# A change to a kernel

A Trainium2 kernel in raw Bass. Each change is traced through the code before it is run; then its result is given, and at the end why.

## The inputs

From the reference program:

~~~python
D_MODEL = 1024
BATCH = 1
SEQ = 512
DEPTH = 1
N_META = 16
BLOCK = 128
LEAD = BLOCK
FOX_HD = 64
FOX_HEADS = D_MODEL // FOX_HD
FOX_W = FOX_HEADS * FOX_HD
RET_HEADS = 4
RET_DK = D_MODEL // (2 * RET_HEADS)
RET_DV = 2 * RET_DK
RET_QK = RET_HEADS * RET_DK
RET_V = RET_HEADS * RET_DV
D_FF = ((8 * D_MODEL // 3 + 127) // 128) * 128
IN_SIZES = (FOX_W, FOX_W, FOX_W, FOX_HEADS, RET_QK, RET_QK, RET_V, RET_V, D_MODEL, D_MODEL)
N_IN = sum(IN_SIZES)
IN_SPLITS = [int(s) for s in np.cumsum(IN_SIZES)[:-1]]
EPS = 1e-6
GN_EPS = 1e-5
ROPE_BASE = 10000.0
FORGET_BIAS_INIT = 3.0
NEG = -1e30
_first_inputs = first_inputs
_narrow_inputs = first_inputs
CHUNK = 64
EPS_2 = 1e-5
N_BRANCH = 2
GMLP_BLOCK = 128
GMLP_WIDTH = 1024
GMLP_GROUPS = 8
GMLP_GDIM = GMLP_WIDTH // GMLP_GROUPS
SSM_INNER = 2 * D_MODEL
SSM_HEAD_DIM = 64
SSM_HEADS = SSM_INNER // SSM_HEAD_DIM
SSM_GROUPS = 4
SSM_HPG = SSM_HEADS // SSM_GROUPS
SSM_STATE = 128
SSM_CONV = 4
SSM_CHUNK = CHUNK
def setup_inputs(seed=0):
    out = dict(first_inputs(seed))
    for name, value in second_inputs(seed + 1).items():
        if name != "x":
            out[name + "_2"] = value
    for name, value in third_inputs(seed + 2).items():
        if name != "x":
            out[name + "_3"] = value
    return out
def setup_inputs(seed=0):
    import zlib
    import numpy as np
    out = dict(_drawn_inputs(seed))
    spreads = {}
    factors = {}
    for name, (base, spread) in spreads.items():
        noise = np.random.default_rng([zlib.crc32(name.encode()), seed]).standard_normal(out[name].shape)
        drawn = base * np.exp(spread * noise) if base else spread * noise
        out[name] = jnp.asarray(drawn.astype(out[name].dtype))
    for name, factor in factors.items():
        out[name] = (out[name] * factor).astype(out[name].dtype)
    return out
~~~

## The kernel

This version passes the check below. Parts that the changes do not touch are left out, as marked.

~~~python
from contextlib import ExitStack
import numpy as np
import concourse.bass as bass
from concourse import mybir
F32 = mybir.dt.float32
ALU = mybir.AluOpType
ACT = mybir.ActivationFunctionType
AX = mybir.AxisListType
P = 128
T = 512
META = 16
TM = T + META
HALF = TM // 2
NT = T // P
# ... lines 15 to 55 left out
    def wait(self, n=None):
        self.eng.wait_ge(*self.sem(self.n if n is None else n))
# ... lines 58 to 128 left out
        self.ps = ctx.enter_context(nc.psum_tensor("psum", [P, 8 * T], F32))
        self.ident, self.ones, self.head_ones, self.causal = (self.sb(ctx, name, P) for name in ("identity", "ones", "head_ones", "causal_mask"))
# ... lines 131 to 137 left out
    def bank(self, b, width=T, rows=P, at=0):
        return self.ps[0:rows, b * T + at:b * T + at + width]
    def wide(self, b, width, rows=P):
        return self.bank(b, rows=rows) if width == T else self.ps[0:rows, b * T:(b + 2) * T].rearrange("p (h n) -> p h n", n=T)[:, :, 0:HALF]
# ... lines 142 to 146 left out
    def __init__(self, K, X, U, gain, eps, made, width=T, bank=6):
        self.K, self.X, self.U, self.gain, self.eps, self.made, self.width, self.first_bank = K, X, U, gain, eps, made, width, bank
# ... lines 149 to 155 left out
        self.scaled = take(KD)
# ... lines 157 to 174 left out
        act.activation(self.u(c), self.x(c), ACT.Copy, scale=self.gain(c)).then_inc(self.unscaled.h, 1)
# ... lines 176 to 195 left out
        K, own = self.K, self.K.own_act.of(act)
        r = self.r() if self.width == T else split(self.r())
        act.wait_ge(*self.summed(1))
        own(act.activation(r, K.wide(self.first_bank, self.width), ACT.Ln, scale=1.0 / D, bias=K.eps[self.eps][:, :]))
        own.wait()
        act.activation(r, r, ACT.Exp, scale=-0.5).then_inc(self.rooted.h, 1)
# ... lines 202 to 206 left out
        self.squared, self.added, self.summed, self.rooted, self.scaled = take(KD), take(KD - 3), take(1), take(1), take(KD)
# ... lines 208 to 214 left out
        act.activation(self.u(c), self.x(c), ACT.Copy, scale=self.gain(c)).then_inc(self.unscaled.h, 1)
# ... lines 216 to 244 left out
        self.squared, self.added, self.summed, self.rooted, self.scaled = take(KD), take(KD - 3), take(2), take(3), take(KD)
# ... lines 246 to 251 left out
        K = self.K
# ... lines 253 to 259 left out
        act.activation(self.second_square(c), self.x(c), ACT.Square, scale=self.gain(c)).then_inc(self.squared.h, 1)
        if c == 0:
            act.wait_ge(*self.gained(1))
        act.activation(self.u(c), self.x(c), ACT.Copy, scale=self.K.gains[:, c:c + 1]).then_inc(self.unscaled.h, 1)
# ... lines 264 to 283 left out
        K, own, r, second = self.K, self.K.own_act.of(act), self.first_r, self.second_r
        act.wait_ge(*self.summed(1))
        own(act.activation(r, K.bank(6), ACT.Ln, scale=1.0 / D, bias=K.eps[self.eps][:, :]))
        own.wait()
        act.activation(second, r, ACT.Exp, scale=-1.0).then_inc(self.rooted.h, 1)
        act.wait_ge(*self.rooted(1))
        act.activation(r, r, ACT.Exp, scale=-0.5).then_inc(self.rooted.h, 1)
        act.wait_ge(*self.weighed(1))
        own(act.activation(second, second, ACT.Ln, scale=1.0 / D, bias=K.eps[self.second_eps][:, :]))
        own.wait()
        act.activation(second, second, ACT.Exp, scale=-0.5).then_inc(self.rooted.h, 1)
    def scale_dve(self, dve, done):
        K, own, first, second = self.K, self.K.own_dve.of(dve), self.first_r, self.second_r
# ... lines 297 to 309 left out
    def __init__(self, K, X, U, up, down, norm, width=T, conv=None, out=None):
        self.K, self.X, self.U, self.up, self.down, self.norm, self.width, self.conv, self.out = K, X, U, up, down, norm, width, conv, out
# ... lines 312 to 316 left out
        self.one, self.three, self.five, self.copied = (take(self.jobs) for _ in range(4))
# ... lines 318 to 348 left out
        K = self.K
# ... lines 350 to 366 left out
        K, own = self.K, self.K.own_pool.of(pool)
# ... lines 368 to 382 left out
        own = self.K.own_pool.of(pool)
# ... lines 384 to 406 left out
        K, norm, up = self.K, self.norm, self.up
# ... lines 408 to 425 left out
        K, up = self.K, plan is self.up
# ... lines 427 to 546 left out
        K, norm = self.K, self.norm
# ... lines 548 to 575 left out
        own = self.K.own_dve.of(dve)
# ... lines 577 to 591 left out
        K, own = self.K, self.K.own_dve.of(dve)
# ... lines 593 to 600 left out
        before = [own(dve.tensor_scalar(acc[ct], raw[ct], weight[ct][0], vector(K, name_b)(channel[ct]), ALU.mult, ALU.add))
                  for ct in range(2)]
# ... lines 603 to 617 left out
        own, at, up = self.K.own_dve.of(dve), 2 * c * TM, self.up.groups
# ... lines 619 to 633 left out
class Arena:
# ... lines 635 to 643 left out
    def blocks(self, at, count, stride, width, rows=slice(0, P)):
        flat = self.buf[rows, at - at % stride:at - at % stride + count * stride]
        return flat.rearrange("p (x n) -> p x n", n=stride)[:, :, at % stride:at % stride + width]
    def strided(self, at, *dims, rows=slice(0, P)):
        return bass.AP(self.buf, rows.start * self.width + at, [[self.width, rows.stop - rows.start]] + [list(n) for n in dims])
# ... lines 649 to 652 left out
def same(ap, count):
    return ap.unsqueeze(1).to_broadcast([ap.shape[0], count, ap.shape[1]])
# ... lines 655 to 696 left out
    def __init__(self, K, plans, banks, sums_at, parts_at, made=None, after=None, by_token=()):
        self.K, self.banks, self.sums_at, self.parts_at, self.made = K, banks, sums_at, parts_at, made
        self.after, self.by_token = after, by_token
# ... lines 700 to 703 left out
        self.one, self.copied, self.three, self.read_three, self.five, self.read_five = (take(n) for _ in range(6))
# ... lines 705 to 717 left out
    def bank(self, x):
        return by(self.K.bank(self.banks[x]), self.H)
# ... lines 720 to 728 left out
        K, own = self.K, self.K.own_pool.of(pool)
# ... lines 730 to 747 left out
        K, own = self.K, self.K.own_pool.of(pool)
# ... lines 749 to 795 left out
        K = self.K
# ... lines 797 to 847 left out
        own = self.K.own_dve.of(dve)
# ... lines 849 to 864 left out
        own, p = self.K.own_dve.of(dve), self.parts_at
# ... lines 866 to 881 left out
        own, first, H = self.K.own_dve.of(dve), tile * TM, self.H
# ... lines 883 to 896 left out
RET_HEADS = 4
RET_DK = 128
RET_DV = 256
PAIR_UNITS = 2 * NT
# ... lines 901 to 905 left out
JOB = 28
RET_SIDE = len(LATE) * JOB // (4 * RET_HEADS)
class FirstMixer:
    def __init__(self, K, d, tables, X, U, plans, scratch, norm):
        self.K, self.d, self.tables, self.X, self.U, self.plans, self.scratch, self.norm = K, d, tables, X, U, plans, scratch, norm
# ... lines 911 to 926 left out
        A = self.A = Arena(self.K.work, WORK)
# ... lines 928 to 938 left out
        self.meta_min, self.total = A.put(2 * PAIR_UNITS), A.put(2 * PAIR_UNITS)
# ... lines 940 to 946 left out
        self.kz, self.qx, self.st = self.L, self.L + T, self.L + 2 * T
# ... lines 948 to 957 left out
        K = self.K
# ... lines 959 to 970 left out
        A, S, tb = self.A, self.s, self.tables
# ... lines 972 to 978 left out
        A, S, tb = self.A, self.s, self.tables
# ... lines 980 to 1018 left out
        A, S, U = self.A, self.s, self.U
# ... lines 1020 to 1040 left out
        own, side, outs = self.K.own_pool.of(pool), self.side, self.outs
# ... lines 1042 to 1074 left out
        A, S = self.A, self.s
# ... lines 1076 to 1082 left out
        S = self.s
# ... lines 1084 to 1094 left out
        for _ in side:
# ... lines 1096 to 1099 left out
        K, plan = self.K, self.plans["fox_f"]
# ... lines 1101 to 1111 left out
        K, A, S = self.K, self.A, self.s
# ... lines 1113 to 1115 left out
        pe.matmul(K.bank(2, rows=NSA_HEADS), A(self.bucket, NSA_HEADS, rows), A(self.hot + part * T, T, rows), start=True, stop=True)\
          .then_inc(S["line_made"].h, 1)
    def bias_line_dve(self, dve, part):
        K, A, S = self.K, self.A, self.s
# ... lines 1120 to 1122 left out
        K, A, S = self.K, self.A, self.s
# ... lines 1124 to 1137 left out
        K, S, U, plan = self.K, self.s, self.U, self.plans["fox_k"]
# ... lines 1139 to 1160 left out
        K, S = self.K, self.s
# ... lines 1162 to 1168 left out
        K, A, S = self.K, self.A, self.s
# ... lines 1170 to 1175 left out
        S = self.s
# ... lines 1177 to 1183 left out
        for at, _ in enumerate(self.early.job_pe(pe, j, self.u_early, ready if j == 0 else lambda pe, m, p: None)):
# ... lines 1185 to 1195 left out
        K, A, S, plan = self.K, self.A, self.s, self.plans["fox_v"]
# ... lines 1197 to 1212 left out
    def units(self):
        return [(p, h, i) for p in range(FOX_PAIRS) for i in reversed(range(NT)) for h in range(2)]
# ... lines 1215 to 1219 left out
    def attention_pe(self, pe, side):
        K, A, S = self.K, self.A, self.s
        units = self.units()
# ... lines 1223 to 1266 left out
    def scores_pe(self, pe, s):
        K, A, S = self.K, self.A, self.s
        p, _, i = self.units()[s]
# ... lines 1270 to 1280 left out
        K, A, S = self.K, self.A, self.s
# ... lines 1282 to 1300 left out
    def turn_y_pe(self, pe, p):
        K, A, S = self.K, self.A, self.s
        pe.wait_ge(*S["tails"](p + 1))
        pe.wait_ge(*S["meta_copied"](p + 1))
        for t in range(NT):
            last = pe.transpose(K.bank(5, P, P, t * P), A(self.q + p * T + t * P, P), K.ident[:, :])
        last.then_inc(S["y_turned"].h, 1)
# ... lines 1308 to 1535 left out
    def attention_act(self, act):
        K, A, S = self.K, self.A, self.s
        units = self.units()
# ... lines 1539 to 1715 left out
    def attention_dve(self, dve, own):
        K, A, S = self.K, self.A, self.s
        units = self.units()
# ... lines 1719 to 1726 left out
        for s in range(n + 8):
            p, rel = s // PAIR_UNITS, s % PAIR_UNITS
            if s < n:
                _, h, i = units[s]
# ... lines 1731 to 1776 left out
    def total_dve(self, dve, own, p):
        A, S = self.A, self.s
        total = A(self.total + (p % 2) * PAIR_UNITS, PAIR_UNITS)
# ... lines 1780 to 1787 left out
    def tail_dve(self, dve, p):
        A, S = self.A, self.s
        dve.wait_ge(*S["weighed_all"](p + 1))
        dve.tensor_tensor(by(A(self.q + p * T, T), 64), by(self.pair_bank(p), 64),
                          spread(A(self.total + (p % 2) * PAIR_UNITS, PAIR_UNITS), 64), ALU.mult).then_inc(S["tails"].h, 1)
# ... lines 1793 to 1807 left out
    def retention_dve(self, dve, own):
# ... lines 1809 to 1812 left out
        R = [A(self.R + c * RET_DV, RET_DV) for c in range(NT)]
        for h in range(RET_HEADS):
# ... lines 1815 to 1821 left out
            for c in range(1, NT):
                own.wait()
                step = dve.scalar_tensor_tensor(out=R[c], in0=R[c - 1], scalar=A(self.zeta + RET_HEADS + h, 1),
# ... lines 1825 to 1910 left out
TILE = 16
class SecondMixer:
# ... lines 1913 to 2007 left out
    def spread_line(self, sp, j):
# ... lines 2009 to 2012 left out
        sp.dma_start(self.A(self.ab + (j % 2) * 2 * T, 2 * T), rows).then_inc(S["ab1" if j % 2 else "ab0"].h, 16)
# ... lines 2014 to 2028 left out
    def tile_pe(self, pe, place):
# ... lines 2030 to 2037 left out
        for kt in range(KD):
            if place == 0:
                pe.wait_ge(*self.norm.scaled(kt + 1))
# ... lines 2041 to 2063 left out
    def gmlp_first_pe(self, pe, m, p):
        if m in (1, 2, 5) and p == 0:
            pe.wait_ge(*self.was_read(len(self.tiles) - 3 + (1, 2, 5).index(m)))
# ... lines 2067 to 2074 left out
    def share(self, slot):
        total = (len(self.tiles) - self.first["xs"] - 2) * TILE + (len(self.gmlp.jobs) + 1) * JOB
# ... lines 2077 to 2137 left out
    def side_ready_pe(self, pe, name, m, p):
# ... lines 2139 to 2144 left out
        elif name == "w_proj_b":
            if m == 1:
                pe.wait_ge(*S["scaled"](2 * p + 2))
# ... lines 2148 to 2166 left out
    def group_pe(self, pe, g):
# ... lines 2168 to 2174 left out
        else:
            pe.wait_ge(*S["copied"](g - 1))
# ... lines 2177 to 2182 left out
    def turn_pe(self, pe, j):
# ... lines 2184 to 2187 left out
        else:
            pe.wait_ge(*S["copied"](SSM_GROUPS))
# ... lines 2190 to 2240 left out
    def gpsimd(self, pool):
# ... lines 2242 to 2245 left out
        pool.wait_ge(*self.norm.scaled(KD))
# ... lines 2247 to 2270 left out
        for n in range(2, len(D.slots)):
# ... lines 2272 to 2280 left out
            if 0 <= g < SSM_GROUPS:
                pool.wait_ge(*self.plans["w_proj_a"].done(3))
                pool.wait_ge(*S["scaled"](16))
# ... lines 2284 to 2304 left out
    def weight_pool(self, pool, j):
# ... lines 2306 to 2310 left out
        pool.tensor_tensor(seg, seg, same(A(self.cbm + (j // 4) * T, T), 2), ALU.mult).then_inc(S["weighted"].h, 1)
    def scalar(self, act):
# ... lines 2313 to 2327 left out
        for g in range(SSM_GROUPS):
# ... lines 2329 to 2331 left out
            act.activation(A(self.bt + g * T, T), K.bank(self.group_banks(g)[0]), ACT.Copy).then_inc(S["copied"].h, 1)
# ... lines 2333 to 2411 left out
    def decays_act(self, act, j):
# ... lines 2413 to 2416 left out
        act.activation(A(self.ab + at, 2 * T), A(self.ab + at, 2 * T), ACT.Exp).then_inc(S["aged_raw"].h, 1)
# ... lines 2418 to 2456 left out
    def group_root_act(self, act, own, g):
# ... lines 2458 to 2460 left out
        if g > 1:
            act.wait_ge(*S["scaled"](4 * (g - 1)))
# ... lines 2463 to 2612 left out
    def convolve_dve(self, dve, own, place):
# ... lines 2614 to 2619 left out
        for n in range(1, 4):
            own.wait()
            step = dve.scalar_tensor_tensor(out=acc[:, n:T], in0=bank[:, 0:T - n], scalar=tap[n], in1=acc[:, n:T], op0=ALU.mult, op1=ALU.add)
            if n < 3:
                own(step)
            else:
                step.then_inc(*self.read(place))
# ... lines 2627 to 2652 left out
    def aged_dve(self, dve, j):
# ... lines 2654 to 2656 left out
        dve.tensor_tensor(ce, ce, same(A(self.ct + (j // 4) * T, T), 2), ALU.mult).then_inc(S["aged"].h, 1)
# ... lines 2658 to 2681 left out
    def normalize_dve(self, dve, own, g):
        A, S = self.A, self.s
        vn = by(A(self.vn + (g % 2) * T, T), P)
# ... lines 2685 to 2690 left out
        dve.tensor_tensor(vn, vn, self.every_block(self.bias, g), ALU.add).then_inc(S["normed"].h, 1)
# ... lines 2692 to 2701 left out
    def scale_dve(self, dve, j):
# ... lines 2703 to 2705 left out
        for t in range(2 * j - 12, 2 * j - 10):
# ... lines 2707 to 2709 left out
            dve.scalar_tensor_tensor(out=y, in0=y, scalar=self.V("ssm_norm_w_2")(t), in1=A(self.r[g % 2], T), op0=ALU.mult, op1=ALU.mult)\
               .then_inc(S["scaled"].h, 1)
NSA_HEADS = 8
# ... lines 2713 to 2716 left out
CW = 32
# ... lines 2718 to 2723 left out
GATE_W = 3 * NSA_HEADS
RWKV_IN = 14
RWKV_TILES = 4
CHUNK = 64
CHUNKS = T // CHUNK
BLOCKS = 2 * NT
# ... lines 2730 to 2732 left out
class ThirdMixer:
# ... lines 2734 to 2780 left out
    def take_signals(self):
        K = self.K
        self.s = {name: K.sems.take(n) for name, n in dict(
            const_a=16 * 4, const_b=16 * 6, bias_landed=16 * P // LINES, lora_landed=16 * 2, scan_landed=16,
# ... lines 2785 to 2791 left out
            scored=64, scaled=64, probs=64, turned=64, copied=64, weighed=64, tails=8, y_turned=4, y_copied=4,
            c_scored=4, c_biased=4, c_probs=4, c_turned=4, c_copied=4, c_weighed=4, c_tail=4).items()}
# ... lines 2794 to 2800 stand in the diff
            mean=4, squared=4, var=4, inverse=4, lifted=4, logged=2, gate=4, gate_copied=4,
            scaled=4, shifted=4, out=4, out_even=4).items()}
        self.made = K.sems.take(KD)
    def early_sync(self, sp):
        A, S, d, tb = self.A, self.s, self.d, self.tables
        sp.wait_ge(*self.norm.made(KD))
        sp.dma_start(by(A(self.gw, KD * GATE_W), GATE_W),
                       d["w_in_3"][0].rearrange("(k p) n -> p k n", p=P)[:, :, 1280:1280 + GATE_W]).then_inc(S["const_a"].h, 16)
# ... lines 2809 to 2820 left out
    def sync(self, sp):
# ... lines 2822 to 2828 left out
        sp.wait_ge(*S["tails"](8))
        sp.dma_start(A(self.masks, 8 * HEAD), tb["chunk_masks"]).then_inc(S["scan_landed"].h, 16)
        sp.wait_ge(*Z["qt_ready"](4))
        sp.wait_ge(*Z["mt_copied"](4))
        sp.dma_start(A(self.g2, T), d["g2_3"][0]).then_inc(Z["g2_landed"].h, 16)
# ... lines 2834 to 2836 left out
    def gpsimd(self, pool):
# ... lines 2838 to 2856 left out
        for t in range(RWKV_TILES):
            bonus = A(self.bonus + t * T, T)
            pool.wait_ge(*S["bonus_copied"](t + 1))
            pool.wait_ge(*S["rw_ready"](RWKV_ORDER.index(8 + t) + 1))
# ... lines 2861 to 2913 left out
    def nsa_in_pe(self, pe):
# ... lines 2915 to 2926 left out
        for k in range(1, 3):
            plan.wait_full(pe, k)
            for t in range(NT):
                for kt in range(KD):
                    if k == 1 and t == 0:
                        pe.wait_ge(*self.norm.scaled(kt + 1))
# ... lines 2933 to 3032 left out
    def units(self):
        return [(i, jj, j, g, br) for i in range(NT) for jj in range(2) for j in (2 * jj, 2 * jj + 1)
                for g in range(NSA_GROUPS) for br in range(2)]
    def attention_pe(self, pe):
        K, A, S = self.K, self.A, self.s
        units = self.units()
# ... lines 3039 to 3043 left out
        for s in range(n + 3):
            if s < n:
                i, _, j, g, br = units[s]
                pe.wait_ge(*(S["scaled"](s - 1) if s > 1 else S["lora_read"](4)))
                pe.matmul(K.bank(s % 2, (i + 1) * P), A(self.q + j * T + i * P, P), A(self.ks + (2 * g + br) * T, (i + 1) * P),
                          start=True, stop=True).then_inc(S["scored"].h, 1)
            if 2 <= s < n + 2:
# ... lines 3051 to 3053 left out
                if u > 1:
                    pe.wait_ge(*S["copied"](u - 1))
                for t in range(i + 1):
                    last = pe.transpose(K.bank(2 + u % 2, P, P, t * P), A(self.L + (u % 3) * T + t * P, P), K.ident[:, :])
                last.then_inc(S["turned"].h, 1)
            if s >= 3:
                u = s - 3
                i, _, j, g, br = units[u]
                group = u // 8
                pe.wait_ge(*S["copied"](u + 1))
                if u % 8 == 0:
                    pe.wait_ge(*(S["tails"](group - 1) if group > 1 else S["rw_ready"](14)))
                wide = HEAD if u % 8 == 7 else P
                for t in range(i + 1):
                    last = pe.matmul(K.bank(4 + group % 2, wide, P, (u % 8) * HEAD), A(self.pt + (u % 2) * T + t * P, P),
# ... lines 3069 to 3079 stand in the diff
        if part == 0:
            pe.wait_ge(*(S["c_tail"](x) if x else S["rw_ready"](14)))
            for j in range(4):
                last = pe.matmul(K.bank(6, 2 * CW, P, j * 2 * CW), A(self.q + j * T + i * P, P), A(self.kc, 2 * CW), start=True, stop=True)
            last.then_inc(S["c_scored"].h, 1)
        elif part == 1:
            pe.wait_ge(*S["c_probs"](x + 1))
            for g in range(NSA_GROUPS):
                last = pe.transpose(K.bank(6, P, P, (2 + g) * P), A(self.lc + g * P, P), K.ident[:, :])
            last.then_inc(S["c_turned"].h, 1)
        else:
            pe.wait_ge(*S["c_copied"](x + 1))
            for g in range(NSA_GROUPS):
                last = pe.matmul(K.bank(6, 256, P, g * 256), A(self.ptc + g * P, P), A(self.vbd + g * 256, 256), start=True, stop=True)
            last.then_inc(S["c_weighed"].h, 1)
    def turn_y_pe(self, pe, x):
        K, A, S = self.K, self.A, self.s
        pe.wait_ge(*S["tails"](2 * x + 2))
        pe.wait_ge(*(S["y_copied"](x) if x else S["kk_rooted"](4)))
        for f in range(NT):
            last = pe.transpose(K.bank(7, P, P, f * P), A(self.yacc + x * T + f * P, P), K.ident[:, :])
        last.then_inc(S["y_turned"].h, 1)
    def scalar(self, act):
# ... lines 3103 to 3116 left out
        for br in range(2):
            for b in range(2):
# ... lines 3119 to 3123 left out
                act.activation(A.blocks(self.vv + at, 2, 2 * P, P), bank[:, :, P:2 * P], ACT.Copy).then_inc(S["kv_copied"].h, 1)
# ... lines 3125 to 3129 left out
        act.activation(A(self.gates, NT * GATE_W), K.bank(2, NT * GATE_W), ACT.Sigmoid).then_inc(S["gates_read"].h, 1)
# ... lines 3131 to 3204 left out
    def square_kk_act(self, act, t):
        S, f = self.s, self.feature_buffers(t)
        act.wait_ge(*S["rw_ready"](RWKV_ORDER.index(4 + t) + 1))
# ... lines 3208 to 3228 left out
    def attention_act(self, act):
        K, A, S = self.K, self.A, self.s
        units = self.units()
        n = len(units)
        for s in range(n + 2):
            if s >= 2:
# ... lines 3235 to 3239 left out
                act.activation(A(self.pt + (u % 2) * T, (i + 1) * P), K.bank(2 + u % 2, (i + 1) * P), ACT.Copy).then_inc(S["copied"].h, 1)
            if s < n:
                i = units[s][0]
                Ls = A(self.L + (s % 3) * T, (i + 1) * P)
                act.wait_ge(*S["scaled"](s + 1))
                act.activation(Ls, Ls, ACT.Exp, scale=-1.0, bias=A(self.stat_min + s, 1), accum_out=A(self.stat_sum + s, 1))\
                    .then_inc(S["probs"].h, 1)
            step, x = s % 16, s // 16
            if s < n and step == 5:
                act.wait_ge(*S["c_biased"](x + 1))
                seen = by(A(self.lc, 8 * CW), CW)[:, :, 0:8 * x + 7]
                act.activation(seen, seen, ACT.Exp, scale=-SCALE).then_inc(S["c_probs"].h, 1)
            if s < n and step == 8:
                act.wait_ge(*S["c_turned"](x + 1))
# ... lines 3254 to 3260 stand in the diff
        act.activation(A.blocks(self.mixed + x * P, NT, T, P), by(K.bank(7), P), ACT.Copy).then_inc(S["y_copied"].h, 1)
    def vector(self, dve):
# ... lines 3263 to 3346 left out
    def scale_compressed_dve(self, dve, own):
# ... lines 3348 to 3353 left out
        dve.tensor_scalar(by(twice, HEAD), same(x, 2), ms, None, ALU.mult).then_inc(S["kc_scaled"].h, 1)
# ... lines 3355 to 3388 left out
    def attention_dve(self, dve, own):
        K, A, S = self.K, self.A, self.s
        units = self.units()
        n = len(units)
        dve.wait_ge(*S["bias_landed"](16 * P // LINES))
        dve.wait_ge(*S["features"](4))
        for s in range(n + 3):
            if s < n:
                i, _, j, g, br = units[s]
# ... lines 3398 to 3401 left out
                dve.tensor_tensor_reduce(out=A(self.L + (s % 3) * T, w), in0=K.bank(s % 2, w),
                                         in1=A(self.bias + (g * 4 + j) * BIAS_W + (3 - i) * P, w), scale=SCALE, scalar=BIG,
                                         op0=ALU.add, op1=ALU.min, accum_out=A(self.stat_min + s, 1)).then_inc(S["scaled"].h, 1)
# ... lines 3405 to 3414 stand in the diff
        lc = by(A(self.lc, 8 * CW), CW)[:, :, 0:seen]
        low = A(self.cmp_stat, 8)
# ... lines 3417 to 3422 left out
        own(dve.tensor_tensor(lc.rearrange("p (g j) n -> p g j n", g=NSA_GROUPS), scores,
                              bias.rearrange("p (g j) n -> p g j n", g=NSA_GROUPS), ALU.add))
        own.wait()
# ... lines 3426 to 3432 stand in the diff
        dve.wait_ge(*S["c_probs"](x + 1))
        own(dve.tensor_reduce(total, by(A(self.lc, 8 * CW), CW)[:, :, 0:8 * x + 7], AX.X, ALU.add))
        own.wait()
# ... lines 3436 to 3443 stand in the diff
        K, A, S = self.K, self.A, self.s
        i, jj, _, _, _ = self.units()[group * 8]
        scale = A(self.tail, 8)
        dve.wait_ge(*S["weighed"](group * 8 + 8))
        own(dve.reciprocal(scale, A(self.stat_sum + group * 8, 8)))
        own.wait()
        gate = A(self.gates + i * GATE_W, GATE_W).rearrange("p (g j b) -> p j g b", g=NSA_GROUPS, b=3)[:, 2 * jj:2 * jj + 2, :, 1:3]
        scale4 = scale.rearrange("p (j g b) -> p j g b", g=NSA_GROUPS, b=2)
        own(dve.tensor_tensor(scale4, scale4, gate, ALU.mult))
# ... lines 3453 to 3460 stand in the diff
        dve.wait_ge(*S["c_tail"](i + 1))
        y = A(self.yacc + i * T, T).rearrange("p (g j n) -> p j g n", g=NSA_GROUPS, n=HEAD)[:, 2 * jj:2 * jj + 2]
        last = dve.tensor_tensor(y, y, out.rearrange("p (j g b n) -> p j g b n", j=2, g=2, b=2)[:, :, :, 0, :], ALU.add)
        last.then_inc(S["tails"].h, 1)
    def blk(self, at, t, x, stride, rows, width=CHUNK):
        return self.A(at + t * BLOCKS * stride + x * stride, width, rows)
    def pairs(self):
        return [(h, c, e) for c in range(NT) for h, e in ((0, 0), (1, 1), (0, 1), (1, 0))]
    def scan_pool(self, pool):
# ... lines 3470 to 3473 left out
        for t in range(RWKV_TILES):
            ends = spread(A(self.ends + t * CHUNKS, CHUNKS), CHUNK)
            if t > 1:
# ... lines 3477 to 3487 stand in the diff
        return bass.AP(self.K.ps, first * T + at, [[8 * T, P], [(second - first) * T, 2], [CHUNK, NT], [1, CHUNK]])
    def heads(self, at, t):
        return self.A.strided(at + t * T, (NT * CHUNK, 2), (CHUNK, NT), (1, CHUNK))
    def masks_of(self, i):
        return self.A(self.masks + i * HEAD, HEAD).unsqueeze(1).unsqueeze(1).to_broadcast([P, 2, NT, HEAD])
# ... lines 3493 to 3499 left out
    def scan_pe(self, pe):
        K, A, S, Z = self.K, self.A, self.s, self.z
        N = range(RWKV_TILES)
        first = [3 * (t % 2) for t in N]
        S_, INV, ST = self.si, self.si + CHUNK, self.st
# ... lines 3505 to 3509 left out
            return lambda x, e: self.blk(ST, t, x, CHUNK, half(e))
        def at_both(t):
# ... lines 3512 to 3533 stand in the diff
                    last = pe.transpose(K.bank(b + 2, P, P, c * P),
                                        A(self.ar + t * T + c * P, P), K.ident[:, :])
                last.then_inc(Z["bca_turned"].h, 1)
# ... lines 3537 to 3542 stand in the diff
                                     A(self.r + t * T + n * CHUNK, CHUNK, half(h)), self.both_of(t, n, h),
                                     start=True, stop=True, skip_group_check=True)
# ... lines 3545 to 3548 left out
                last.then_inc(Z["scb"].h, 1)
            for t in both:
                b = 4 * (t % 2)
                pe.wait_ge(*Z["scb_masked"](t + 1))
# ... lines 3553 to 3557 left out
                last.then_inc(Z["scc"].h, 1)
# ... lines 3559 to 3565 stand in the diff
            self.product_pe(pe, t, b, at_st(t), at_s(t))
            self.product_pe(pe, t, b + 1, at_s(t), at_st(t)).then_inc(Z["l1"].h, 1)
            pe.wait_ge(*Z["v_copied"](4))
            self.product_pe(pe, t, b + 2, lambda x, e: self.blk(self.ar, t, x, CHUNK, half(e)),
                            lambda x, e: A(self.vn + t * T + (x % NT) * P + (x // NT) * CHUNK, CHUNK, half(e))).then_inc(Z["w0"].h, 1)
        for t in N:
            b = first[t]
            pe.wait_ge(*Z["l1_copied"](t + 1))
            pe.wait_ge(*Z["inv1"](t + 1))
# ... lines 3575 to 3601 left out
        for t in N:
            b = first[t]
            pe.wait_ge(*Z["l4_grown"](t + 1))
            if t < 2:
# ... lines 3606 to 3611 stand in the diff
            pe.wait_ge(*Z["m1_copied"](t + 1))
            pe.wait_ge(*Z["x16"](t + 1))
# ... lines 3614 to 3650 left out
        pe.wait_ge(*S["y_copied"](4))
# ... lines 3652 to 3662 left out
        for t in N:
            if t > 1:
                pe.wait_ge(*Z["y_copied"](t - 1))
# ... lines 3666 to 3690 left out
        for _ in rest:
# ... lines 3692 to 3699 left out
        for k in range(2, plan.slots):
            plan.wait_full(pe, k)
            for ct in range(2 * k, 2 * k + 2):
# ... lines 3703 to 3708 stand in the diff
        return self.K.bank(4 + 2 * (t % 2) + e)
    def transition_pe(self, pe, t):
# ... lines 3711 to 3752 left out
    def early_products_pe(self, pe):
# ... lines 3754 to 3759 left out
        pe.wait_ge(*Z["g2_landed"](16))
# ... lines 3761 to 3771 left out
    def centre_pe(self, pe, t):
        Z = self.z
        pe.wait_ge(*Z["y_copied"](t + 1))
        pe.wait_ge(*(Z["lifted"](t - 1) if t > 1 else Z["y_copied"](3)))
        pe.matmul(self.K.bank(4 + t % 2), self.A(self.centre, P), self.A(self.st + t * T, T), start=True, stop=True).then_inc(Z["mean"].h, 1)
    def variance_pe(self, pe, t):
        Z = self.z
        pe.wait_ge(*Z["squared"](t + 1))
        pe.wait_ge(*(Z["logged"](1) if t > 1 else Z["y_copied"](4)))
# ... lines 3781 to 3783 left out
    def scale(self, t):
        return self.A(self.si + t * T, T)
    def scan_act(self, act):
        K, A, S, Z = self.K, self.A, self.s, self.z
        N = range(RWKV_TILES)
        first = [3 * (t % 2) for t in N]
        def copy(dst, src, name):
            act.activation(dst, src, ACT.Copy).then_inc(Z[name].h, 1)
        def s_of(t):
# ... lines 3793 to 3799 stand in the diff
            act.activation(self.U[:, self.bn + t * T:self.bn + (t + 1) * T], K.bank(b), ACT.Copy)
# ... lines 3801 to 3806 stand in the diff
            act.wait_ge(*Z["inv1"](t + 1))
            act.activation(s_of(t), by(K.bank(b), CHUNK), ACT.Copy)
            copy(A(self.st + t * T, T), K.bank(b + 1), "l1_copied")
            act.wait_ge(*Z["w0"](t + 1))
            copy(A(self.v + t * T, T), K.bank(b + 2), "w0_copied")
        for t in N:
# ... lines 3813 to 3815 left out
            copy(A(self.st + t * T, T), K.bank(b + 2), "l2_copied")
        for t in N:
            act.wait_ge(*Z["l3"](t + 1))
            copy(A(self.st + t * T, T), K.bank(first[t] + 1), "l3_copied")
# ... lines 3820 to 3841 left out
        for t in N:
            act.wait_ge(*Z["lifted"](t + 1))
            act.activation(self.square(t), A(self.st + t * T, T), ACT.Square).then_inc(Z["squared"].h, 1)
# ... lines 3845 to 3852 left out
    def scan_dve(self, dve):
# ... lines 3854 to 3858 left out
        def inv_of(t):
            return A.blocks(self.si + t * 2 * T + CHUNK, BLOCKS, 2 * CHUNK, CHUNK)
        def s_of(t):
            return A.blocks(self.si + t * 2 * T, BLOCKS, 2 * CHUNK, CHUNK)
        def grow(t, bank, name):
            dve.tensor_tensor(inv_of(t), inv_of(t), bank, ALU.add).then_inc(Z[name].h, 1)
        dve.wait_ge(*S["scan_landed"](16))
        for both in (N[0:2], N[2:4]):
            for t in both:
                b = 4 * (t % 2)
                dve.wait_ge(*Z["scb"](t + 1))
                dve.tensor_tensor(A.two(self.si + t * 2 * T, self.rr + t * 2 * T, BLOCKS, 2 * CHUNK, CHUNK),
                                  K.ps[:, b * T:(b + 2) * T].rearrange("p (x b n) -> p x b n", b=2, n=CHUNK),
# ... lines 3872 to 3883 stand in the diff
                   .then_inc(Z["scc_masked"].h, 1)
        for t in N:
# ... lines 3886 to 3905 left out
        for t in N:
# ... lines 3907 to 3910 left out
            dve.tensor_tensor(r, r, self.bank_pair(b, b + 1, NT * CHUNK), ALU.add).then_inc(Z["qt_ready"].h, 1)
# ... lines 3912 to 3924 left out
        for t in N:
            dve.wait_ge(*Z["mean"](t + 1))
            dve.tensor_copy(A(self.st + t * T, T), K.bank(4 + t % 2)).then_inc(Z["lifted"].h, 1)
        for t in N:
# ... lines 3929 to 3931 left out
            dve.scalar_tensor_tensor(out=y, in0=y, scalar=V("ln_x_w_3")(t), in1=self.scale(t), op0=ALU.mult, op1=ALU.mult)\
               .then_inc(Z["scaled"].h, 1)
            dve.wait_ge(*S["bonus_ready"](t + 1))
            dve.wait_ge(*Z["scaled"](t + 1))
# ... lines 3936 to 4019 left out
def three_blocks_kernel(nc, d, tables, columns, scratch, sums, out):
    with ExitStack() as ctx:
# ... lines 4022 to 4050 left out
        def _(sp):
# ... lines 4052 to 4060 left out
        def _(pool):
# ... lines 4062 to 4073 left out
        def _(pe):
# ... lines 4075 to 4083 left out
        def _(act):
# ... lines 4085 to 4098 left out
        def _(dve):
# ... lines 4100 to 4108 left out
def shape_tables():
# ... lines 4110 to 4126 left out
    masks = [near[0] & (fr < to), fr <= to, fr < to, fr <= to, near[0] & (fr > to), near[1] & ~near[0] & (fr > to),
# ... lines 4128 to 4173 left out
~~~

## The check

Each version is built for the chip and then run in the instruction-level simulator with its race detector on. The run must end, and the outputs must be finite and agree with the reference within bounds. A version can fail by a data race, a semaphore race, a deadlock, NaN or inf, wrong values, a read of memory that it has not written, or a refusal by the build. The simulator fills memory that was never written with NaN and refuses most reads of bytes that still belong to an earlier tile. The race detector takes semaphore waits and drains, with what follows from them, as order. Queue order serves between TensorE's matmuls and transposes, except in the row-tile case below; on another engine it does not order a compute instruction's write after an earlier compute instruction's read, whatever the distance. It also counts as data races, when nothing orders them, two engines on one PSUM bank and 32-partition quadrant, reads included; two matmuls from different row tiles of one tiling mode into one bank and quadrant; and two Pool instructions in which different Q7 cores both read or both write the same 16 partitions, the cores being counted from each operand's start partition. A wait on an engine's compute instruction covers its earlier compute instructions. Most reads of SBUF or PSUM bytes last written under another tensor's name are refused, padding included.

## Change 1, to the kernel above

~~~diff
--- before.py
+++ after.py
@@ -2794,7 +2794,7 @@
     def take_scan_signals(self):
         K = self.K
         self.z = {name: K.sems.take(n) for name, n in dict(
-            g2_landed=16, be_ready=4, v_turned=4, v_copied=4, bca_turned=4, bca_copied=4, scb=4, scb_masked=4, ab_masked=4, scc=4, scc_masked=4,
+            g2_landed=16, be_ready=4, v_turned=4, v_copied=4, bca_turned=4, bca_copied=4, scb=4, scb_masked=4, st_masked=4, ab_copied=4, rk_masked=4, scc=4, scc_masked=4,
             inv1=4, w0=4, w0_copied=4, l1=4, l1_copied=4, l2=4, l2_copied=4, l2_grown=4, l3=4, l3_copied=4, l3_grown=4, l4=4, l4_grown=4,
             m1=4, m1_copied=4, x16=4, m2=4, m2_grown=4, m3=4, m3_copied=4, x32=4, m4=4, m4_grown=4, gu=4, gu_copied=4,
             mt_copied=4, qt=4, qt_ready=4, fed=4, chained=24, state=28, y_started=4, y_done=4, y_copied=4,
@@ -3069,11 +3069,10 @@
                                      A(self.vv + t * 2 * P + br * P + g * HEAD, wide), start=t == 0, stop=t == i)
                 last.then_inc(S["weighed"].h, 1)
             step = s % 16
-            if s < n and step in (3, 6, 9):
-                self.compressed_pe(pe, s // 16, (3, 6, 9).index(step))
+            if s < n and step in (3, 7, 10):
+                self.compressed_pe(pe, s // 16, (3, 7, 10).index(step))
             if s >= 16 and step == 13:
                 self.turn_y_pe(pe, s // 16 - 1)
-        self.turn_y_pe(pe, NT - 1)
     def compressed_pe(self, pe, x, part):
         K, A, S = self.K, self.A, self.s
         i = x
@@ -3254,7 +3253,6 @@
                 act.activation(A(self.ptc, 2 * P), K.bank(6, 2 * P, P, 2 * P), ACT.Copy).then_inc(S["c_copied"].h, 1)
             if s >= 16 and step == 15:
                 self.copy_y_act(act, x - 1)
-        self.copy_y_act(act, NT - 1)
     def copy_y_act(self, act, x):
         K, A, S = self.K, self.A, self.s
         act.wait_ge(*S["y_turned"](x + 1))
@@ -3405,10 +3403,16 @@
             step, x = s % 16, s // 16
             if s < n and step == 4:
                 self.compressed_scores_dve(dve, own, x)
-            if s < n and step == 10:
+            if s < n and step == 9:
+                self.compressed_scale_dve(dve, own, x)
+            if s < n and step == 11:
                 self.compressed_tail_dve(dve, own, x)
-            if s >= 10 and (s - 10) % 8 == 0:
-                self.tail_dve(dve, own, (s - 10) // 8)
+            if s >= 12 and s % 8 == 4:
+                self.tail_dve(dve, own, (s - 12) // 8)
+            if s >= 12 and s % 8 == 5:
+                self.add_tail_dve(dve, own, (s - 13) // 8)
+        self.tail_dve(dve, own, n // 8 - 1)
+        self.add_tail_dve(dve, own, n // 8 - 1)
     def compressed_scores_dve(self, dve, own, x):
         K, A, S = self.K, self.A, self.s
         i, seen = x, 8 * x + 7
@@ -3426,7 +3430,7 @@
         own(dve.tensor_reduce(low, lc, AX.X, ALU.min))
         own.wait()
         dve.tensor_tensor(lc, lc, spread(low, seen), ALU.subtract).then_inc(S["c_biased"].h, 1)
-    def compressed_tail_dve(self, dve, own, x):
+    def compressed_scale_dve(self, dve, own, x):
         K, A, S = self.K, self.A, self.s
         i = x
         total, scale = A(self.cmp_stat + 8, 8), A(self.cmp_stat + 16, 8)
@@ -3436,8 +3440,11 @@
         own(dve.reciprocal(total, total))
         own.wait()
         dve.wait_ge(*S["gates_read"](2))
-        own(dve.tensor_tensor(scale, total, A(self.gates + i * GATE_W, GATE_W)[:, 0:GATE_W:3], ALU.mult))
-        own.wait()
+        self.compressed_scaled = own(dve.tensor_tensor(scale, total, A(self.gates + i * GATE_W, GATE_W)[:, 0:GATE_W:3], ALU.mult))
+    def compressed_tail_dve(self, dve, own, x):
+        K, A, S = self.K, self.A, self.s
+        i, scale = x, A(self.cmp_stat + 16, 8)
+        own.wait(self.compressed_scaled)
         dve.wait_ge(*S["c_weighed"](x + 1))
         dve.tensor_tensor(by(A(self.yacc + i * T, T), HEAD), by(K.bank(6), HEAD), spread(scale, HEAD), ALU.mult).then_inc(S["c_tail"].h, 1)
     def tail_dve(self, dve, own, group):
@@ -3453,8 +3460,12 @@
         own.wait()
         out = A(self.tmp, T)
         own(dve.tensor_tensor(by(out, HEAD), by(K.bank(4 + group % 2), HEAD), spread(scale, HEAD), ALU.mult))
-        at_tail = own.n
-        own.wait()
+        self.tail_scaled = own.n
+    def add_tail_dve(self, dve, own, group):
+        A, S = self.A, self.s
+        i, jj, _, _, _ = self.units()[group * 8]
+        out = A(self.tmp, T)
+        own.wait(self.tail_scaled)
         parts = out.rearrange("p (x b n) -> p x b n", b=2, n=HEAD)
         own(dve.tensor_tensor(parts[:, :, 0, :], parts[:, :, 0, :], parts[:, :, 1, :], ALU.add))
         own.wait()
@@ -3477,11 +3488,22 @@
                 pool.wait_ge(*Z["bca_turned"](t - 1))
             pool.tensor_tensor(by(A(self.be[t % 2], T), CHUNK), by(A(self.r + t * T, T), CHUNK), ends, ALU.mult)
             pool.tensor_tensor(by(A(self.ce[t % 2], T), CHUNK), by(A(self.k + t * T, T), CHUNK), ends, ALU.mult).then_inc(Z["be_ready"].h, 1)
-        for t in range(RWKV_TILES):
-            p = A.blocks(self.si + t * 2 * T, BLOCKS, 2 * CHUNK, CHUNK)
-            pool.wait_ge(*Z["scb_masked"](t + 1))
-            pool.tensor_tensor(A.blocks(self.si + t * 2 * T + CHUNK, BLOCKS, 2 * CHUNK, CHUNK), p, same(A(self.masks + 7 * HEAD, HEAD), BLOCKS),
-                               ALU.add).then_inc(Z["inv1"].h, 1)
+        pool.wait_ge(*S["scan_landed"](16))
+        for both in ((0, 1), (2, 3)):
+            for t in both:
+                pool.wait_ge(*Z["ab_copied"](t + 1))
+                pool.tensor_tensor(self.heads(self.st, t), self.ab(t), self.masks_of(4), ALU.mult).then_inc(Z["st_masked"].h, 1)
+            for t in both:
+                p = A.blocks(self.si + t * 2 * T, BLOCKS, 2 * CHUNK, CHUNK)
+                pool.wait_ge(*Z["scb_masked"](t + 1))
+                pool.tensor_tensor(A.blocks(self.si + t * 2 * T + CHUNK, BLOCKS, 2 * CHUNK, CHUNK), p, same(A(self.masks + 7 * HEAD, HEAD), BLOCKS),
+                                   ALU.add).then_inc(Z["inv1"].h, 1)
+            for t in both:
+                pool.wait_ge(*Z["scc"](t + 1))
+                pool.tensor_tensor(self.heads(self.r, t), self.ab(t), self.masks_of(5), ALU.mult)
+                pool.tensor_tensor(self.heads(self.k, t), self.ab(t), self.masks_of(6), ALU.mult).then_inc(Z["rk_masked"].h, 1)
+    def ab(self, t):
+        return self.A.strided(self.lc if t % 2 else self.vn + 4 * T, (NT * CHUNK, 2), (CHUNK, NT), (1, CHUNK))
     def both_of(self, t, n, h):
         return self.A.strided(self.ar + t * T + n * CHUNK, (4 * T, 2), (1, CHUNK), rows=half(h))
     def bank_pair(self, first, second, at=0):
@@ -3512,22 +3534,22 @@
             return lambda x, e: self.blk(S_, t, x, 2 * CHUNK, half(e), 2 * CHUNK)
         pe.wait_ge(*S["rw_ready"](14))
         for t in N:
-            pe.wait_ge(*(S["c_tail"](4), S["y_copied"](4), Z["v_copied"](1), Z["v_copied"](2))[t])
+            pe.wait_ge(*(S["c_tail"](4), S["scaled"](64), S["scaled"](64), S["copied"](64))[t])
             for c in range(NT):
-                last = pe.transpose(K.bank(6 + t % 2, P, P, c * P), A(self.v + t * T + c * P, P), K.ident[:, :])
+                last = pe.transpose(K.bank(self.v_bank(t), P, P, c * P), A(self.v + t * T + c * P, P), K.ident[:, :])
             last.then_inc(Z["v_turned"].h, 1)
-        pe.wait_ge(*S["copied"](64))
-        pe.wait_ge(*S["tails"](8))
         for first_of_pair in (0, 2):
             both = (first_of_pair, first_of_pair + 1)
             for t in both:
                 b = 4 * (t % 2)
                 pe.wait_ge(*Z["be_ready"](t + 1))
+                if t == 0:
+                    pe.wait_ge(*Z["v_copied"](4))
                 if t == 1:
-                    pe.wait_ge(*Z["v_copied"](4))
+                    self.turn_y_pe(pe, NT - 1)
                 if t > 1:
                     pe.wait_ge(*Z["scc_masked"](t - 1))
-                    pe.wait_ge(*Z["ab_masked"](t - 1))
+                    pe.wait_ge(*Z["ab_copied"](t - 1))
                 for c in range(NT):
                     pe.transpose(K.bank(b, P, P, c * P), A(self.be[t % 2] + c * P, P), K.ident[:, :])
                     pe.transpose(K.bank(b + 1, P, P, c * P), A(self.ce[t % 2] + c * P, P), K.ident[:, :])
@@ -3537,6 +3559,8 @@
             for t in both:
                 b = 4 * (t % 2)
                 pe.wait_ge(*Z["bca_copied"](t + 1))
+                if t == 1:
+                    pe.wait_ge(*S["y_copied"](4))
                 for h, c, e in self.pairs():
                     n = 2 * c + e
                     last = pe.matmul(K.ps[half(e), (b + h) * T + c * P:(b + h) * T + (c + 1) * P],
@@ -3559,7 +3583,8 @@
         for t in N:
             b = first[t]
             pe.wait_ge(*Z["scc_masked"](min(t + 3, 4)))
-            pe.wait_ge(*Z["ab_masked"](min(t + 3, 4)))
+            pe.wait_ge(*Z["ab_copied"](min(t + 3, 4)))
+            pe.wait_ge(*Z["st_masked"](t + 1))
             if t > 1:
                 pe.wait_ge(*Z["l1_copied"](t - 1))
                 pe.wait_ge(*Z["w0_copied"](t - 1))
@@ -3606,6 +3631,7 @@
                 pe.wait_ge(*Z["l3_grown"](t + 3))
             else:
                 pe.wait_ge(*Z["m1_copied"](t - 1))
+            pe.wait_ge(*Z["rk_masked"](t + 1))
             self.product_pe(pe, t, b, lambda x, e: self.blk(self.r, t, x, CHUNK, half(e)), at_inv(t)).then_inc(Z["m1"].h, 1)
         for t in N:
             b = first[t]
@@ -3703,6 +3729,8 @@
                 for kt in range(KD):
                     last = self.out_product_pe(pe, ct, kt)
                 last.then_inc(*((K.stream.used, 1) if ct % 2 else (Z["out_even"].h, 1)))
+    def v_bank(self, t):
+        return (6, 0, 1, 2)[t]
     def chain_bank(self, t):
         return self.K.bank((6, 7, 4, 5)[t])
     def y_bank(self, t, e):
@@ -3793,7 +3821,7 @@
             return A.blocks(self.si + t * 2 * T, BLOCKS, 2 * CHUNK, CHUNK)
         for t in N:
             act.wait_ge(*Z["v_turned"](t + 1))
-            copy(A(self.vn + t * T, T), K.bank(6 + t % 2), "v_copied")
+            copy(A(self.vn + t * T, T), K.bank(self.v_bank(t)), "v_copied")
         for t in N:
             b = 4 * (t % 2)
             act.wait_ge(*Z["bca_turned"](t + 1))
@@ -3801,6 +3829,14 @@
             act.activation(self.U[:, self.cn + t * T:self.cn + (t + 1) * T], K.bank(b + 1), ACT.Copy)
             copy(A(self.an + t * T, T).rearrange("p (h c n) -> p c h n", h=2, n=CHUNK),
                  K.bank(b + 2).rearrange("p (c h n) -> p c h n", h=2, n=CHUNK), "bca_copied")
+            if t == 0:
+                self.copy_y_act(act, NT - 1)
+            if t % 2:
+                for x in (t - 1, t):
+                    act.wait_ge(*Z["scb"](x + 1))
+                    if x > 1:
+                        act.wait_ge(*Z["rk_masked"](x - 1))
+                    copy(self.ab(x), self.bank_pair(4 * (x % 2) + 2, 4 * (x % 2) + 3), "ab_copied")
         for t in N:
             b = first[t]
             act.wait_ge(*Z["l1"](t + 1))
@@ -3872,12 +3908,7 @@
                                   mask(0, 2).rearrange("p x (b n) -> p x b n", n=CHUNK), ALU.mult).then_inc(Z["scb_masked"].h, 1)
             for t in both:
                 b = 4 * (t % 2)
-                ab = self.bank_pair(b + 2, b + 3)
-                dve.tensor_tensor(self.heads(self.st, t), ab, self.masks_of(4), ALU.mult)
                 dve.wait_ge(*Z["scc"](t + 1))
-                dve.wait_ge(*Z["be_ready"](t + 1))
-                dve.tensor_tensor(self.heads(self.r, t), ab, self.masks_of(5), ALU.mult)
-                dve.tensor_tensor(self.heads(self.k, t), ab, self.masks_of(6), ALU.mult).then_inc(Z["ab_masked"].h, 1)
                 products = K.ps[:, b * T:(b + 2) * T].rearrange("p (x b n) -> p b x n", b=2, n=CHUNK)
                 dve.tensor_tensor(by(A(self.ar + t * T, T), CHUNK), products[:, 0], mask(2), ALU.mult)
                 dve.tensor_tensor(A.blocks(self.rr + t * 2 * T + CHUNK, BLOCKS, 2 * CHUNK, CHUNK), products[:, 1], mask(3), ALU.mult)\
~~~

### Trace

1. Hunks in order.
- take_scan_signals: `ab_masked` goes; `st_masked`, `ab_copied`, `rk_masked`, 4 each, arrive.
- PE attention: compressed parts at steps 3, 7, 10; the last `turn_y_pe` leaves.
- ACT attention: the last `copy_y_act` leaves.
- DVE attention: compressed scale at step 9, its tail at 11; group tails split over s%8 = 4 and 5, with group 7 after the loop.
- `compressed_scale_dve` / `compressed_tail_dve`: split, with a saved own count.
- `tail_dve` / `add_tail_dve`: split, `self.tail_scaled`, buffer tmp.
- scan_pool: masks st, r and k from the `ab` buffer in SBUF; new `ab(t)` at vn+4T or lc.
- scan_pe: v goes to banks 6,0,1,2; new waits; `turn_y_pe(3)` at t == 1; waits before l1 and m1; `v_bank`.
- scan_act: v copies, y copy, ab copies.
- scan_dve: the three mask products leave.

2. Compressed chain, x=0. PE s=3 gives c_scored(1); DVE s=4 gives c_biased; ACT s=5 gives c_probs; PE s=7 transposes; ACT s=8 copies ptc; PE s=10 weighs; DVE s=11 reads bank 6. DVE at 11 needs only PE work of s≤11. The next part 0, at s=19, waits c_tail(1), made at s=11. For x=3 the steps are s=51, 55, 58 and 59, all below 64. No cycle, and bank 6 has one user at a time.

3. Group tails. `s >= 12 and s % 8 == 4` gives s=12→0, 20→1, 60→6; `== 5` gives 13→0, 21→1, 61→6; the loop ends at s=66 and group 7 follows. All eight are made once. Group 0's weighed(8) is made by PE at s=10. PE at u=16 (s=19) waits tails(1), made at DVE s=13, whose scored(14) came earlier. PE at u=56 (s=59) waits tails(6), made at s=53. Turns of y at s=29, 45, 61 need tails(2), (4), (6), made at s=21, 37, 53. No deadlock.

4. Can tmp be overwritten while the previous add reads it? The next `tail_dve` first does reciprocal, `own(...)`, `own.wait()`, and a wait on a compute instruction covers the earlier compute instructions on that engine. The add into y is earlier, so it is covered. The read of tmp after its write has `own.wait(self.tail_scaled)`. `at_tail` has no other printed use.

5. Is `own(...)` returning a count? Its printed use at `before = [own(...) for ct in range(2)]` keeps the results in a list, which fits a returned count, and `wait(self, n=None)` takes one. The body of the call is left out. cmp_stat+16 is rewritten only after waits inside the next compressed scores and scale, so the earlier read is covered.

6. v transposes. t=0, bank 6, waits c_tail(4). t=1, bank 0, and t=2, bank 1, wait scaled(64), which covers DVE reads of both score banks. t=3, bank 2, waits copied(64), covering banks 2 and 3. ACT copies from the same `v_bank(t)`.

7. First pair. t=0 transposes into banks 0,1,2 after v_copied(4). t=1 calls `turn_y_pe(3)`: tails(8), y_copied(3) (ACT s=63), bank 7. It then transposes to banks 4,5,6. Banks 4 and 5 were last read by tails, covered by tails(8); bank 6 by v_copied. scb of t=0 writes 0..3, and bank 3 is free by copied(64). scb of t=1 writes bank 7 after y_copied(4).

8. Does ACT meet PE in a cycle? ACT: v copies, bca(1), y copy (needs y_turned(4), which PE issues after bca_turned(1) without needing bca_copied), bca(2), then scb(1), copy ab(0), scb(2), copy ab(1). PE scb(1) needs bca_copied(1); scb(2) needs bca_copied(2) and y_copied(4). All precede. be_ready(2) comes from Pool without any wait on the scan; be_ready(3) and (4) need bca_turned(1) and (2). Closed.

9. Second pair. PE t=2 waits scc_masked(1), ab_copied(1); t=3 waits (2). ACT x=2 waits rk_masked(1) before rewriting ab(0); Pool gives that after ab_copied(2), scb_masked(2), scc(1), all first-pair events. x=3 waits rk_masked(2). Pool's st product precedes rk_masked on its queue, and the wait covers it. No cycle.

10. Pool writes r(t), k(t) that Pool and PE read earlier. `scc(t+1)` follows be_ready(t+1) on PE, and PE's scb reads too, so both are ordered. Pool's bonus reads are earlier Pool work covered by be_ready. Masks are loaded by DMA after tails(8), and Pool now waits scan_landed(16). All Pool operands are SBUF; the Trainium skill's PSUM page says that GpSimd cannot touch PSUM, and the ACT copy serves that. Every operand spans the same 128 partitions, so each core keeps to its own 16.

11. Banks during the scan: DVE reads b, b+1, ACT reads b+2, b+3, and PE scc writes b, b+1 after scb_masked. Different banks, so the collision rule of the Trainium skill's PSUM page is kept. l1 at t=0 uses banks 0..2 after ab_copied(3) and scc_masked(3); at t=1 banks 3..5 after (4).

12. Later readers. l1 reads st after st_masked(t+1); ACT overwrites st after l1. m1 reads r after rk_masked(t+1), and PE's later k reads follow it. DVE's lost be_ready wait is implied by scc.

13. Does earlier copying overrun live attention data? vn(1..3), an(0) and U bn, cn may now be written before tails(8). PE has issued every weighing before the scan, and a wait on its increment covers them, so pt, vv, q, ks and L are done. tmp, gates, tail, stat_sum and yacc stay live. Where vn and an lie against them is left out. ab(0) at vn+4T and ab(1) at lc are written after y_copied(4), and so after tails(8). lc holds 256 columns; the 512 used reach what follows it, and that layout is left out too. Width and what lives at vn+4T cannot be told.

14. Operands: ab is [P,2,4,64], contiguous 512, matching bank_pair and heads. Semaphore growth is eight counts in a shared pool.

15. No fault shows in the printed lines. The riskiest new access is ACT's rewrite of the ab buffer while Pool reads it, closed by `act.wait_ge(*Z["rk_masked"](x - 1))`. What remains is the unseen arena layout for the earlier vn and an writes. A pass is forecast, with a data race as the next most likely result.

Verdict before the run: it passes the check (chance of passing: 77 in 100).

### Result

The version passed the check. It also gave the right result on a Trainium2 chip.

## Why change 1 passed

A near version failed with a data race:

~~~text
PsumBankConflict: PSUM bank conflict (core 0): DVE READ(psum) and the earlier Activation READ(psum) both use PSUM bank 2, partitions 0-31, and nothing orders them: the earlier instruction is Activation instruction #1001 and engine DVE is only synchronized with Activation instructions through #1000.
Prior Instruction I-17912 : ACT Activation wait:S[stage_signal_66]>=11 out=[dt.float32@work_set+29696:[[35200, 128], [1, 512]]] in=[dt.float32@psum_set+1024:[[4096, 128], [512, 2], [1, 256]], 0, 1, 0] func=ActivationFunctionType.Copy  update:S[stage_signal_69]++1
[cut]
~~~

From that version to this one (the hunks that bear on the fault; 3 others are left out):

~~~diff
--- before.py
+++ after.py
@@ -3489,16 +3489,20 @@
             pool.tensor_tensor(by(A(self.be[t % 2], T), CHUNK), by(A(self.r + t * T, T), CHUNK), ends, ALU.mult)
             pool.tensor_tensor(by(A(self.ce[t % 2], T), CHUNK), by(A(self.k + t * T, T), CHUNK), ends, ALU.mult).then_inc(Z["be_ready"].h, 1)
-        for t in range(RWKV_TILES):
-            p = A.blocks(self.si + t * 2 * T, BLOCKS, 2 * CHUNK, CHUNK)
-            pool.wait_ge(*Z["scb_masked"](t + 1))
-            pool.tensor_tensor(A.blocks(self.si + t * 2 * T + CHUNK, BLOCKS, 2 * CHUNK, CHUNK), p, same(A(self.masks + 7 * HEAD, HEAD), BLOCKS),
-                               ALU.add).then_inc(Z["inv1"].h, 1)
-            if t % 2:
-                for x in (t - 1, t):
-                    ab = A.strided(self.ab_at(x), (NT * CHUNK, 2), (CHUNK, NT), (1, CHUNK))
-                    pool.wait_ge(*Z["ab_copied"](x + 1))
-                    pool.wait_ge(*Z["scc"](x + 1))
-                    pool.tensor_tensor(self.heads(self.r, x), ab, self.masks_of(5), ALU.mult)
-                    pool.tensor_tensor(self.heads(self.k, x), ab, self.masks_of(6), ALU.mult).then_inc(Z["rk_masked"].h, 1)
+        pool.wait_ge(*S["scan_landed"](16))
+        for both in ((0, 1), (2, 3)):
+            for t in both:
+                pool.wait_ge(*Z["ab_copied"](t + 1))
+                pool.tensor_tensor(self.heads(self.st, t), self.ab(t), self.masks_of(4), ALU.mult).then_inc(Z["st_masked"].h, 1)
+            for t in both:
+                p = A.blocks(self.si + t * 2 * T, BLOCKS, 2 * CHUNK, CHUNK)
+                pool.wait_ge(*Z["scb_masked"](t + 1))
+                pool.tensor_tensor(A.blocks(self.si + t * 2 * T + CHUNK, BLOCKS, 2 * CHUNK, CHUNK), p, same(A(self.masks + 7 * HEAD, HEAD), BLOCKS),
+                                   ALU.add).then_inc(Z["inv1"].h, 1)
+            for t in both:
+                pool.wait_ge(*Z["scc"](t + 1))
+                pool.tensor_tensor(self.heads(self.r, t), self.ab(t), self.masks_of(5), ALU.mult)
+                pool.tensor_tensor(self.heads(self.k, t), self.ab(t), self.masks_of(6), ALU.mult).then_inc(Z["rk_masked"].h, 1)
+    def ab(self, t):
+        return self.A.strided(self.lc if t % 2 else self.vn + 4 * T, (NT * CHUNK, 2), (CHUNK, NT), (1, CHUNK))
     def both_of(self, t, n, h):
         return self.A.strided(self.ar + t * T + n * CHUNK, (4 * T, 2), (1, CHUNK), rows=half(h))
@@ -3581,6 +3584,6 @@
             b = first[t]
             pe.wait_ge(*Z["scc_masked"](min(t + 3, 4)))
-            pe.wait_ge(*Z["ab_masked"](min(t + 3, 4)))
             pe.wait_ge(*Z["ab_copied"](min(t + 3, 4)))
+            pe.wait_ge(*Z["st_masked"](t + 1))
             if t > 1:
                 pe.wait_ge(*Z["l1_copied"](t - 1))
@@ -3836,5 +3837,5 @@
                     if x > 1:
                         act.wait_ge(*Z["rk_masked"](x - 1))
-                    copy(A.strided(self.ab_at(x), (NT * CHUNK, 2), (CHUNK, NT), (1, CHUNK)), self.bank_pair(4 * (x % 2) + 2, 4 * (x % 2) + 3), "ab_copied")
+                    copy(self.ab(x), self.bank_pair(4 * (x % 2) + 2, 4 * (x % 2) + 3), "ab_copied")
         for t in N:
             b = first[t]
@@ -3908,6 +3909,4 @@
             for t in both:
                 b = 4 * (t % 2)
-                ab = self.bank_pair(b + 2, b + 3)
-                dve.tensor_tensor(self.heads(self.st, t), ab, self.masks_of(4), ALU.mult).then_inc(Z["ab_masked"].h, 1)
                 dve.wait_ge(*Z["scc"](t + 1))
                 products = K.ps[:, b * T:(b + 2) * T].rearrange("p (x b n) -> p b x n", b=2, n=CHUNK)
~~~

The easiest break is at the score banks b+2 and b+3. ACT copies them with `copy(self.ab(x), self.bank_pair(...), "ab_copied")` once `scb(x + 1)` arrives. In the near version DVE was released by the same scores and read the same pair: `dve.tensor_tensor(self.heads(self.st, t), ab, self.masks_of(4), ALU.mult)`. No wait ran between the two reads.

The message shows an ACT Copy from `psum_set+1024` with `[512, 2]`, so banks 2 and 3, against a DVE read of bank 2. DVE was synchronized only through Activation #1000, and the copy is #1001. The DVE instruction is not printed; it is likely that st product for an even tile.

In the passing version ACT is the only reader of the pair. DVE keeps `products`, in banks b and b+1. Pool makes st from SBUF after `pool.wait_ge(*Z["ab_copied"](t + 1))`, and PE holds l1 behind `ab_copied` and `pe.wait_ge(*Z["st_masked"](t + 1))`. Before the change DVE alone read the pair for these masks.

The deciding rule, two engines on one bank and quadrant, reads included, stands in the message and in the Trainium skill's PSUM page. That page measured the error for ScalarE and VectorE reads on trn2. The near version on a chip: not run.

The trace in hindsight. The forecast was right. Step 11 decided it: DVE reads b and b+1, ACT reads b+2 and b+3. Step 15 named another access, the rewrite of the ab buffer against Pool's reads, also really closed by `rk_masked`.

Step 13 says "ab(0) at vn+4T and ab(1) at lc are written after y_copied(4)", and this holds. For ab(0) it does not come from scb(1), which PE issues before its y_copied(4) wait. It comes from ACT's own order: `self.copy_y_act(act, NT - 1)` runs at t == 0, and the copies into ab(0) and ab(1) start at t == 1. The order after tails(8) comes from ACT's earlier wait on y_turned(4).

Step 5 on own's return value and step 13 on the arena layout rested on left-out lines. The pass shows no detected fault from either in that run.

To carry over. When a PSUM evacuation moves to a second engine, check that every remaining reader of those banks on the first engine is gone or ordered by a wait; being released by the same matmul semaphore does not order two reads.
